# A change to a kernel

A Trainium2 kernel in raw Bass. Each change is traced through the code before it is run; then its result is given, and at the end why.

## The inputs

From the reference program:

~~~python
D_MODEL = 1024
BATCH = 1
SEQ = 512
DEPTH = 2
DEC_BATCH = 8
DEC_SEQ = 1
PAST_LEN = 1024
PAGE_SIZE = 128
N_HEADS = 16
HEAD_DIM = D_MODEL // N_HEADS
N_KV_HEADS = 4
GROUP = N_HEADS // N_KV_HEADS
ROPE_FRACTION = 4
ROPE_THETA = 500000.0
N_IDX_HEADS = 8
IDX_DIM = 64
TOPK_MAX = 256
D_FF = 2816
CONV_W = 3
Q_BLOCK = 128
N_MIXERS = 2
N_A_LAYERS = (DEPTH + 1) // 2
N_B_LAYERS = DEPTH // 2
EPS = 1e-6
FORGET_BIAS_MEAN = 4.0
QKV_COLS = (N_HEADS + 2 * N_KV_HEADS) * HEAD_DIM
IN_A_COLS = QKV_COLS + N_IDX_HEADS * IDX_DIM + IDX_DIM + N_IDX_HEADS
IN_B_COLS = QKV_COLS + N_HEADS
A_SPLITS = (N_HEADS * HEAD_DIM, (N_HEADS + N_KV_HEADS) * HEAD_DIM, QKV_COLS,
            QKV_COLS + N_IDX_HEADS * IDX_DIM, QKV_COLS + N_IDX_HEADS * IDX_DIM + IDX_DIM)
B_SPLITS = (N_HEADS * HEAD_DIM, (N_HEADS + N_KV_HEADS) * HEAD_DIM, QKV_COLS)
kernel_name = 'hybrid_dsa_fox_convffn_adaln_step'
~~~

The reference program's inputs, by name, type and shape:

~~~text
x_prompt: float32 [1, 512, 1024]
x_sample: float32 [8, 1, 1024]
cache_k_a: float32 [1, 80, 128, 4, 64]
cache_v_a: float32 [1, 80, 128, 4, 64]
cache_kidx_a: float32 [1, 80, 128, 64]
cache_k_b: float32 [1, 80, 128, 4, 64]
cache_v_b: float32 [1, 80, 128, 4, 64]
cache_logf_b: float32 [1, 80, 128, 16]
state_conv: float32 [2, 8, 2, 2816]
page_table: int32 [8, 8]
c_prompt: float32 [1, 1024]
c_sample: float32 [8, 1024]
w_ada: float32 [2, 1024, 6144]
b_ada: float32 [2, 6144]
g_mix: float32 [2, 1024]
g_ffn: float32 [2, 1024]
w_in_a: float32 [1, 1024, 2120]
w_o_a: float32 [1, 1024, 1024]
w_in_b: float32 [1, 1024, 1552]
b_f: float32 [1, 16]
w_o_b: float32 [1, 1024, 1024]
w_up: float32 [2, 1024, 5632]
conv_w: float32 [2, 3, 2816]
conv_b: float32 [2, 2816]
w_down: float32 [2, 2816, 1024]
g_final: float32 [1024]
~~~

## The kernel

This version passes the check below. Parts that the changes do not touch are left out, as marked.

~~~python
from contextlib import ExitStack
import numpy as np
import concourse.bass as bass
from concourse import mybir
F32 = mybir.dt.float32
F32R = mybir.dt.float32r
I32 = mybir.dt.int32
ALU = mybir.AluOpType
ACT = mybir.ActivationFunctionType
AX = mybir.AxisListType
ds = bass.ds
P = 128
D = 1024
SEQ = 512
NS = 8
TOK = SEQ + NS
HT = TOK // 2
KC = D // P
NH, NKV, HD = 16, 4, 64
# ... lines 20 to 22 left out
NPG = PAST // PAGE
# ... lines 24 to 32 left out
QT = SEQ // P
# ... lines 34 to 38 left out
NADA = 6 * D // P
# ... lines 40 to 130 left out
def build(nc, I, O):
    with ExitStack() as ctx:
# ... lines 133 to 135 left out
        def S(name):
            if name not in sems:
                sems[name] = ctx.enter_context(nc.semaphore(name))
            return sems[name]
        ps = ctx.enter_context(nc.psum_tensor("ps", [P, 8, 512], F32))
        def pair(p, rows=P, lo=0):
            return ps[lo:lo + rows, 2 * p:2 * p + 2, 0:HT]
# ... lines 143 to 146 left out
        ones = sb("ones", [P, P])
        zeros = sb("zeros", [P, P])
        epsc = sb("epsc", [P, 1])
# ... lines 150 to 153 left out
        xT = sb("xT", [P, KC, TOK])
# ... lines 155 to 169 left out
        sq = sb("sq", [P, 2, TOK])
        rt = sb("rt", [P, TOK])
# ... lines 172 to 176 left out
        A_N = 19900
        arena = sb("arena", [P, A_N])
        at = [0]
# ... lines 180 to 186 left out
        hT = arena[:, A_N - KC * TOK:A_N].rearrange("p (k t) -> p k t", k=KC)
        xload = part(QT * D, 0).rearrange("p (t d) -> p t d", t=QT)
        xsload = part(D)
        cload = part(D)
# ... lines 191 to 242 left out
        at[0] = A_N - KC * TOK
# ... lines 244 to 259 left out
        ytok = part(2 * D, 0).rearrange("p (b d) -> p b d", b=2)
        ysam = part(D)
        def v520(a):
            return a.rearrange("p (a t) -> p a t", a=2)
# ... lines 264 to 274 left out
        def panel_view(s, cols=PC):
            return ring[:, s, :].rearrange("p (k c) -> p k c", c=PC)[:, :, 0:cols]
# ... lines 277 to 286 left out
        def pages_view(s, cols):
            return ring[:, s, 0:NPG * cols].rearrange("p (j c) -> p j c", c=cols)
        class Chain:
            n = 0
            def __init__(self, eng):
                self.eng = eng
            def link(self, ins):
                Chain.n += 1
                ins.then_inc(S("dve_step"), 1)
                self.eng.wait_ge(S("dve_step"), Chain.n)
# ... lines 297 to 303 left out
        def phase_end(eng, me):
            phase_n[me] += 1
            eng.drain().then_inc(S(f"phase_{me}"), 1)
            for e in ENG:
                if e != me:
                    eng.wait_ge(S(f"phase_{e}"), phase_n[me])
        def settle(dve, n=0):
            dve.memset(scrap[0:1, n:n + 1], 0.0)
        def load_panel(sp, sec, i, j, w, k0, nk, c0, cols=PC):
            s = slot_free(sp, sec, i, j)
            src = w.rearrange("(k p) c -> p k c", p=P)[:, k0:k0 + nk, ds(c0, cols)]
            sp.dma_start(panel_view(s, cols)[:, 0:nk, :], src).then_inc(S(f"ring_full{s}"), 16)
        def load_x(eng, t):
            eng.dma_start(xload[:, t, :], I["x_prompt"][0][t * P:t * P + P, :]).then_inc(S(f"in_x{t}"), 16)
# ... lines 318 to 322 left out
        def gather_rows(pool, out, cache, b):
            rows = cache.rearrange("g (u n) c -> (g u) (n c)", n=NPG)
            return pool.indirect_dma_start(out=out, out_offset=None, in_=rows,
# ... lines 326 to 330 left out
        def _(sp):
# ... lines 332 to 346 left out
            for j, (c0, cols) in enumerate(((NH * HD, PC), (NH * HD + PC, PC), (IK0, 72), (IQ0, PC), (IQ0 + PC, PC))):
                load_panel(sp, "head0", 0, j, wa, 0, KC, c0, cols)
# ... lines 349 to 369 left out
                            for x in range(j - 1, j + 1):
                                load_panel(sp, "ada1", i, x, I["w_ada"][1], 0, KC, (i * 4 + (NUP + 2 + x - NADA // 2)) * PC)
                with sp.Fori(0, 2) as i:
                    for j in range(6):
                        load_panel(sp, f"dn{l}", i, j, I["w_down"][l], *GROUPS[j // 2], (i * 2 + j % 2) * PC)
        def split_high(act, sec, i, j, h, nk=HK, cols=PC):
            s, _, full = fill(sec, i, j)
            if h == 0:
                act.wait_ge(S(full_name(sec, s)), full)
            act.wait_ge(S("w_used"), half_no(sec, i, j, h) + 1)
            act.activation(wH[:, h, 0:nk, 0:cols], panel_view(s)[:, HK * h:HK * h + nk, 0:cols], ACT.Copy).then_inc(S("w_hi"), 1)
        def split_low(eng, sec, i, j, h, nk=HK, cols=PC, sem="w_lo"):
            s, _, _ = fill(sec, i, j)
            eng.wait_ge(S("w_hi"), half_no(sec, i, j, h) + 1)
            eng.tensor_tensor(wL[:, h, 0:nk, 0:cols], panel_view(s)[:, HK * h:HK * h + nk, 0:cols],
                              wH[:, h, 0:nk, 0:cols].bitcast(F32), ALU.subtract).then_inc(S(sem), 1)
        def half_ready(pe, sec, i, j, h):
            s, _, _ = fill(sec, i, j)
            pe.wait_ge(S("w_lo"), half_no(sec, i, j, h) + 1)
            if h == 1:
                pe.sem_inc(S(f"ring_free{s}"), 1)
        def mm_tile(pe, h, t, p, k0, nk, first, last, wait=None):
            for kc in range(nk):
                if wait is not None:
                    wait(k0 + kc)
                for n, (w, mov) in enumerate(((wH, hH), (wH, hL), (wL, hH))):
                    for half in range(2):
                        ins = pe.matmul(ps[:, 2 * p + half, 0:HT], w[:, h, kc, t * P:t * P + P],
                                        mov[:, k0 + kc, half * HT:half * HT + HT],
                                        start=(first and kc == 0 and n == 0), stop=(last and kc == nk - 1 and n == 2))
            return ins
        def mm_half(pe, h, pairs, k0, nk, first, last, wait=None, mid=None):
            for t, p in enumerate(pairs):
                ins = mm_tile(pe, h, t, p, k0, nk, first, last, wait if t == 0 else None)
                if t == 0 and mid is not None:
                    ins.then_inc(S(mid), 1)
            ins.then_inc(S("w_used"), 1)
        def mm_panel(pe, sec, i, j, pairs, wait=None):
            for h in range(2):
                half_ready(pe, sec, i, j, h)
                mm_half(pe, h, pairs, HK * h, HK, h == 0, h == 1, wait)
        def ada_panel(pe, sec, i, j, bank):
            s = panel_ready(pe, sec, i, j)
            for kc in range(KC):
                q = 32 * (kc % 4)
                ins = pe.matmul(ps[q:q + 32, bank, 0:PC], cT[:, kc, :], panel_view(s)[:, kc, :], start=(kc < 4), stop=(kc >= 4))
            panel_used(ins, s)
        early_rows = kmore[:, 0:2 * PC].rearrange("p (b c) -> p b c", b=2)
        early_taps = rt[:, 0:FC * NS].rearrange("p (k c) -> p k c", k=FC)
        def ada_turn(pe, n, x, bank, rows=sq):
            pe.wait_ge(S("ad_row"), n + 1)
            for m in range(2):
                c = CC * m
                ins = pe.matmul(ps[:, bank, c:c + CC], rows[:, x % 2, m * P:m * P + P], const[:, K_SUM:K_SUM + CC], start=True, stop=True)
            ins.then_inc(S("ad_turn"), 1)
        def ada_row(act, sec, i, j, x, bank, rows=sq):
            s, before, _ = fill(sec, i, j)
            act.wait_ge(S(f"ring_free{s}"), before + 1)
            act.activation(rows[:, x % 2, 0:PC], ps[:, bank, 0:PC], ACT.Copy).then_inc(S("ad_row"), 1)
        def ada_result(act, n, bank):
            act.wait_ge(S("ad_turn"), n + 1)
            for m in range(2):
                mt, c = n * 2 + m, CC * m
                ins = act.activation(ada[:, ds(mt, 1), :].rearrange("p o c -> p (o c)"), ps[:, bank, c:c + CC], ACT.Identity,
                                     bias=badaT[:, ds(mt, 1)])
            ins.then_inc(S("ad_out"), 1)
        def pe_ada(pe, sec, panels, n0):
            per = len(RING[sec][0])
            for x in range(panels + 1):
                if x < panels:
                    ada_panel(pe, sec, x // per, x % per, x % 4)
                if x >= 1:
                    ada_turn(pe, n0 + x - 1, x - 1, 4 + (x - 1) % 4)
        def act_ada(act, sec, panels, n0):
            per = len(RING[sec][0])
            for x in range(panels + 1):
                if x < panels:
                    if x >= 2:
                        act.wait_ge(S("ad_turn"), n0 + x - 1)
                    ada_row(act, sec, x // per, x % per, x, x % 4)
# ... lines 450 to 455 stand in the diff
            elif n:
                eng.wait_ge(S(f"dn{n // 2 - 1}_free"), 4 + kc + 1)
# ... lines 458 to 466 stand in the diff
        def add_rows(pe, rows, first, last):
            for half in range(2):
                ins = pe.matmul(ps[:, half, 0:HT], ones[:, :], rows[:, half * HT:half * HT + HT], start=first, stop=last)
            return ins
        def summed(n, kc):
            return KC + 2 * (n - 1) + kc - 5 if n else kc + 1
        def act_square(act, n, kc):
            if n == 0 and kc >= 2:
                act.wait_ge(S("rms_sum"), summed(0, kc - 2))
            if n and kc >= 3:
                act.wait_ge(S("rms_acc"), 5 * (n - 1) + kc - 2)
            x_done(act, n, kc)
            out = rt[:, :] if n and kc == 0 else sq[:, kc % 2, :]
            act.activation(out, xT[:, kc, :], ACT.Square).then_inc(S("rms_sq"), 1)
        def act_rms(act, n):
            for kc in range(KC):
                if n in NEXT and kc == KC - 2:
                    for h in range(2):
                        split_high(act, NEXT[n], 0, 0, h)
                act_square(act, n, kc)
            act_root(act, n)
# ... lines 488 to 503 stand in the diff
                    act.wait_ge(S("rms_t"), n * KC + kc + 1)
                    if kc == 0:
                        act.wait_ge(S("rms_mod"), n + 1)
                    act.activation(hT[:, kc, 0:SEQ], hT[:, kc, 0:SEQ], ACT.Identity, bias=shift[:, kc, 0:1], scale=modA[:, kc, 0:1])\
                        .then_inc(S("rms_v"), 1)
                if kc >= 1:
                    act.wait_ge(S("rms_v"), n * KC + kc)
                    act.wait_ge(S("rms_s"), n * KC + kc)
                    act.activation(hH[:, kc - 1, :], hT[:, kc - 1, :], ACT.Copy).then_inc(S("rms_hi"), 1)
        def pool_rms(pool, n):
            for kc in range(1, KC - 2):
                pool.wait_ge(S("rms_sq"), n * KC + kc + 1)
                pool.tensor_tensor(rt[:, :], rt[:, :], sq[:, kc % 2, :], ALU.add).then_inc(S("rms_acc"), 1)
                pool.wait_ge(S("rms_acc"), 5 * (n - 1) + kc)
        def pool_mod(pool, n, shift):
            pool.wait_ge(S("rms_mod"), n + 1)
            for kc in range(KC):
                hs = hT[:, kc, SEQ:TOK]
                pool.wait_ge(S("rms_t"), n * KC + kc + 1)
                in_turn(pool, pool.tensor_tensor(hs, hs, modA[:, kc, 1:CC], ALU.mult))
                pool.tensor_tensor(hs, hs, shift[:, kc, 1:CC], ALU.add).then_inc(S("rms_s"), 1)
        def dve_gain(dve, n, scale, gain):
            dve.scalar_tensor_tensor(out=modA[:, :, :], in0=scale, scalar=1.0, in1=gain.unsqueeze(2).to_broadcast([P, KC, CC]),
                                     op0=ALU.add, op1=ALU.mult).then_inc(S("rms_mod"), 1)
        def dve_mod(dve, n):
            for kc in range(KC + 2):
                if n and kc < KC:
                    normed(dve, n, kc)
                if kc >= 2:
                    dve.wait_ge(S("rms_hi"), n * KC + kc - 1)
                    dve.tensor_tensor(hL[:, kc - 2, :], hT[:, kc - 2, :], hH[:, kc - 2, :].bitcast(F32), ALU.subtract)\
                        .then_inc(S("rms_lo"), 1)
        def split_input(pe, n):
            return lambda kc: pe.wait_ge(S("rms_lo"), n * KC + kc + 1)
        TILES = [[(0, 0, P, "k"), (0, P, P, "k"), (1, 0, P, "v"), (1, P, P, "v"), (2, 0, 72, "ikw"),
                  (3, 0, P, "iq"), (3, P, P, "iq"), (4, 0, P, "iq"), (4, P, P, "iq")],
                 [(0, 0, P, "k"), (0, P, P, "k"), (1, 0, P, "v"), (1, P, P, "v")]]
        def tiles_in(l, pn):
            return sum(1 for tile in TILES[l] if tile[0] == pn)
        def last_in(l, t):
            return t + 1 == len(TILES[l]) or TILES[l][t + 1][1] == 0
        def head_cols(l, pn):
            return 72 if l == 0 and pn == 2 else PC
        def rotates(l, t):
            return l == 0 and TILES[l][t][3] != "v"
        def turned(l, t):
            return TILES[l][t][3] != "iq"
        def copied(l, t):
            return TILES[l][t][3] in ("k", "ikw")
        def upto(test, l, t):
            return sum(1 for u in range(t + 1) if test(l, u))
        def src_of(l, t):
            return (fm if rotates(l, t) else raw)[:, t % 3, :]
        def pe_fdots(pe):
            s = panel_ready(pe, "fg1", 0, 0)
            for k0 in (0, 4):
                for half in range(2):
                    for q in range(4):
                        ins = pe.matmul(ps[32 * q:32 * q + 32, 6 + half, 0:HT], panel_view(s)[:, k0 + q, 0:32],
                                        hT[:, k0 + q, half * HT:half * HT + HT], start=(k0 == 0), stop=(k0 == 4))
            ins.then_inc(S("gate_pe"), 1)
            pe.sem_inc(S(f"ring_free{s}"), 1)
        def pe_fsum(pe):
            pe.wait_ge(S("fg_raw"), 1)
            pick = const[:, K_SUM + NH:K_SUM + 2 * NH]
            for q in range(QT):
                pe.matmul(ps[:, 5, q * NH:q * NH + NH], fgraw[:, q * P:q * P + P], pick, start=True, stop=True)
            pe.matmul(ps[0:NS, 5, QT * NH:QT * NH + NH], fgraw[:, SEQ:TOK], pick, start=True, stop=True).then_inc(S("gate_pe"), 1)
        def pe_past(pe):
            slot, before, _ = fill("logf", 0, 0)
            pe.wait_ge(S(f"ring_free{slot}"), before + 1)
            pe.wait_ge(S("gate_dve"), 1)
            for n in range(NPG):
                ins = pe.transpose(ps[:, 4 + n // 4, (n % 4) * P:(n % 4) * P + P], cs[:, n * P:n * P + P], ident)
            ins.then_inc(S("gate_pe"), 1)
        def pe_cum(pe):
            pe.wait_ge(S("hd1_raw"), 3)
            pe.wait_ge(S("gate_dve"), 2)
            for kb in range(QT):
                ins = pe.matmul(ps[HD:HD + NH, 0, kb * P:SEQ], lf[:, kb, :], const[:, K_TRI + 384:K_TRI + 384 + SEQ - kb * P],
# ... lines 584 to 592 left out
        def act_gate(act):
            z, e = zf.rearrange("p (t h) -> p t h", t=5), zg.rearrange("p (t h) -> p t h", t=5)
            act.wait_ge(S("gate_pe"), 1)
            act.activation(v520(fgraw), pair(3), ACT.Copy).then_inc(S("fg_raw"), 1)
# ... lines 597 to 599 left out
            act.activation(e, e, ACT.Exp, scale=-1.0).then_inc(S("lf_act"), 1)
            act.wait_ge(S("lf_act"), 2)
            act.activation(e, e, ACT.Ln, bias=ones[:, 0:1]).then_inc(S("lf_act"), 1)
        def act_cum(act):
            act.wait_ge(S("gate_pe"), 4)
            for g in range(NKV):
                act.activation(kaug[HD:HD + NH, g, 0:SEQ], ps[HD:HD + NH, 0, :], ACT.Copy, scale=const[HD:HD + NH, K_HG + g:K_HG + g + 1])
# ... lines 607 to 610 left out
        def dve_gate(dve):
# ... lines 612 to 617 left out
            dve.tensor_tensor(z[:, 0:QT, :], ps[:, 5, 0:QT * NH].rearrange("p (t h) -> p t h", t=QT),
                              bfb[:, :].unsqueeze(1).to_broadcast([P, QT, NH]), ALU.add)
            dve.tensor_tensor(zf[0:NS, QT * NH:5 * NH], ps[0:NS, 5, QT * NH:5 * NH], bfb[0:NS, :], ALU.add).then_inc(S("gate_dve"), 1)
# ... lines 621 to 623 left out
            dve.tensor_tensor(lgx[0:NS, :].rearrange("p (b h) -> p b h", h=NH), const[0:NS, K_E16:K_E16 + P].rearrange("p (b h) -> p b h", h=NH),
                              lf[0:NS, QT, :].unsqueeze(1).to_broadcast([NS, NS, NH]), ALU.mult).then_inc(S("gate_dve"), 1)
            dve.wait_ge(S("gate_pe"), 4)
            dve.tensor_copy(ckS[HD:HD + NH, :], ps[HD:HD + NH, 0, :]).then_inc(S("gate_dve"), 1)
        def dve_cum(dve):
# ... lines 629 to 632 left out
            dve.tensor_reduce(lfT[:, PAST:PAST + 1], ps[:, 1, P:P + NS], AX.X, ALU.add).then_inc(S("lf_past"), 1)
            dve.wait_ge(S("lf_past"), 2)
            ch.link(dve.tensor_tensor_scan(cs, lfT, lfT, 0.0, ALU.add, ALU.bypass))
            dve.tensor_scalar(biasS, cs[:, 0:PAST], cs[:, PAST:PAST + 1], -1.0 / SCALE, ALU.subtract, ALU.mult)
        def pe_head(pe, l):
            tag, sec = f"hd{l}", f"head{l}"
            T = TILES[l]
            for t in range(len(T) + 2):
# ... lines 641 to 652 left out
                if 0 <= u < len(T) and rotates(l, u):
# ... lines 654 to 656 left out
                    rows = min(T[u][2], P) if T[u][3] != "ikw" else HD
                    for half in range(2):
                        ins = pe.matmul(ps[0:rows, 4 + half, 0:HT], swap[0:rows, 0:rows],
                                        raw[0:rows, u % 3, half * HT:half * HT + HT], start=True, stop=True)
                    ins.then_inc(S(f"{tag}_rot"), 1)
                u = t - 2
                if 0 <= u < len(T) and turned(l, u):
                    rows = T[u][2]
# ... lines 665 to 670 left out
                    src = src_of(l, u)
                    for q in range(QT):
                        pe.transpose(ps[:, 6, q * P:q * P + rows], src[0:rows, q * P:q * P + P], ident[0:rows, 0:rows])
                    pe.transpose(ps[0:NS, 7, 0:rows], src[0:rows, SEQ:TOK], ident[0:rows, 0:rows]).then_inc(S(f"{tag}_tr"), 1)
# ... lines 675 to 681 left out
        def act_head(act, l):
            tag = f"hd{l}"
            T = TILES[l]
            def tok_major(t):
                rows, kind = T[t][2], T[t][3]
                act.wait_ge(S(f"{tag}_tr"), upto(turned, l, t))
                src = ps[:, 6, :].rearrange("p (q c) -> p q c", q=QT)[:, :, 0:rows]
                big, new, c0 = {"k": (ktok, knew, P * (t % 2)), "v": (Vt, vnew, P * (t % 2)), "ikw": (ikw, ikws, 0)}[kind]
                act.activation(big[:, 0:QT, c0:c0 + rows], src, ACT.Copy)
                act.activation(new[0:NS, c0:c0 + rows], ps[0:NS, 7, 0:rows], ACT.Copy).then_inc(S(f"{tag}_tok"), 1)
            def keep(src, new, name, n, sem):
                act.wait_ge(S(f"{tag}_tok"), n)
                act.dma_start(O[f"{name}_{'ab'[l]}_p"].rearrange("(t p) c -> p t c", p=P), src).then_inc(S(sem), 16)
                act.dma_start(O[f"{name}_{'ab'[l]}_s"], new[0:NS, :]).then_inc(S(sem), 16)
            sec = f"head{l}"
            for t in range(len(T) + 2):
                if t < len(T):
                    pn, m0, rows, _ = T[t]
# ... lines 700 to 712 left out
                    act.activation(v520(raw[0:rows, t % 3, :]), pair(t % 2, rows), ACT.Copy).then_inc(S(f"{tag}_raw"), 1)
# ... lines 714 to 736 left out
        def dve_head(dve, l):
            tag = f"hd{l}"
            T = TILES[l]
            ch = Chain(dve)
            for t in range(len(T)):
# ... lines 742 to 747 left out
                rows = HD if T[t][3] == "ikw" else P
# ... lines 749 to 751 left out
                dve.tensor_tensor(sq[0:rows, 0, :], raw[0:rows, t % 3, :], const[0:rows, K_COS:K_COS + TOK], ALU.mult)
                dve.wait_ge(S(f"{tag}_rot"), upto(rotates, l, t))
                ch.link(dve.tensor_tensor(v520(sq[0:rows, 1, :]), pair(2, rows), v520(const[0:rows, K_SIN:K_SIN + TOK]), ALU.mult))
# ... lines 755 to 760 left out
                out = iqN[:, t - 5, :] if T[t][3] == "iq" else fm[0:rows, t % 3, :]
                dve.tensor_tensor(out, sq[0:rows, 0, :], sq[0:rows, 1, :], ALU.add).then_inc(S(f"{tag}_fm"), 1)
# ... lines 763 to 774 left out
        def pool_head(pool, l):
            tag = f"hd{l}"
            T = TILES[l]
            for t in range(len(T)):
# ... lines 779 to 784 left out
                src, kind = src_of(l, t), T[t][3]
                if kind == "k":
                    in_turn(pool, pool.tensor_copy(kaug[0:HD, 2 * t, :], src[0:HD, :]))
                    in_turn(pool, pool.tensor_copy(kaug[0:HD, 2 * t + 1, :], src[HD:P, :]))
                    ins = pool.tensor_copy(knT[:, t, :], src[:, SEQ:TOK])
                else:
                    in_turn(pool, pool.tensor_copy(ikT[0:HD, :], src[0:HD, :]))
                    ins = pool.tensor_copy(ikT[HD:P, :], src[0:HD, :])
# ... lines 793 to 906 left out
        def dve_score(dve):
            ch = Chain(dve)
            dve.tensor_tensor(iwx[0:NS, :].rearrange("p (b h) -> p b h", h=NIH), const[0:NS, K_E8:K_E8 + 64].rearrange("p (b h) -> p b h", h=NIH),
                              ikws[0:NS, HD:72].unsqueeze(1).to_broadcast([NS, NS, NIH]), ALU.mult).then_inc(S("sk_iwx"), 1)
            for u in range(3 * NIH):
# ... lines 912 to 915 left out
                if h == 0:
                    ins = dve.tensor_scalar(sc[:, qt - 1, 0:w], x, iw, None, ALU.mult)
                else:
                    ins = dve.scalar_tensor_tensor(out=sc[:, qt - 1, 0:w], in0=x, scalar=iw, in1=sc[:, qt - 1, 0:w], op0=ALU.mult, op1=ALU.add)
                ins.then_inc(S("sc_acc"), 1)
                dve.wait_ge(S("sc_acc"), u + 1)
                if h == NIH - 1:
                    ch.link(dve.tensor_tensor(sc[:, qt - 1, 0:w], sc[:, qt - 1, 0:w], const[:, K_CAU + SEQ - w:K_CAU + SEQ], ALU.add))
        def dve_topk(dve):
            ch = Chain(dve)
            dve.tensor_copy(maskP[:, 0, 0:P], const[:, K_CAU + SEQ - P:K_CAU + SEQ])
            for qt in range(1, QT):
# ... lines 928 to 932 left out
                dve.tensor_scalar(maskP[:, qt, 0:w], sc[:, qt - 1, 0:w], 0.5 * TAKEN, NEG, ALU.is_gt, ALU.mult)
# ... lines 934 to 1030 left out
        def act_raw(act, l, i, n, t):
# ... lines 1032 to 1036 left out
            act.activation(v520(raw2[:, t, :]), pair(QPAIR), ACT.Copy).then_inc(S("at_raw"), 1)
# ... lines 1038 to 1040 left out
        def to_qst(eng, copy, l, n, t):
            eng.wait_ge(S("at_s"), n * NU + 1)
            eng.wait_ge(S("at_qall"), n + 1)
            copy(qst[0:HD, 2 * t, :], raw2[0:HD, t, :])
            copy(qst[0:HD, 2 * t + 1, :], raw2[HD:P, t, :]).then_inc(S("at_q"), 1)
        def act_attn(act, l):
# ... lines 1047 to 1053 left out
            def units(n, nxt):
                for u in range(NU + 2):
                    if u < NU:
# ... lines 1057 to 1060 left out
                        act.activation(Pr[:, u % 2, 0:w], Sm[:, u % 2, 0:w], ACT.Exp, bias=nm[:, u:u + 1],
# ... lines 1062 to 1089 left out
        def dve_attn(dve, l):
            n0 = l * NKV
            def rope(n, t):
                dve.wait_ge(S("at_raw"), n * 2 + (t + 1))
                dve.tensor_tensor(sq[:, 0, :], raw2[:, t, :], const[:, K_COS:K_COS + TOK], ALU.mult).then_inc(S("at_rp"), 1)
                dve.wait_ge(S("at_rot"), n * 2 + (t + 1))
                dve.tensor_tensor(v520(sq[:, 1, :]), pair(QPAIR), v520(const[:, K_SIN:K_SIN + TOK]), ALU.mult).then_inc(S("at_pair"), 1)
                dve.wait_ge(S("at_rp"), n * 2 + (t + 1))
                dve.wait_ge(S("at_pair"), n * 2 + (t + 2))
                dve.tensor_tensor(raw2[:, t, :], sq[:, 0, :], sq[:, 1, :], ALU.add).then_inc(S("at_rope"), 1)
# ... lines 1100 to 1104 left out
            def outputs(g, n, qt):
                dve.wait_ge(S("at_o"), n * NU + (qt * GR + GR))
                dve.reciprocal(rl[:, qt * GR:qt * GR + GR], lsum[:, qt * GR:qt * GR + GR]).then_inc(S("at_rl"), 1)
                dve.wait_ge(S("at_rl"), n * QT + (qt + 1))
                dve.tensor_tensor(On[:, qt % 2, :].rearrange("p (h d) -> p h d", h=GR),
                                  ps[:, 4, 0:PC].rearrange("p (h d) -> p h d", h=GR),
                                  rl[:, qt * GR:qt * GR + GR].unsqueeze(2).to_broadcast([P, GR, HD]), ALU.mult)\
# ... lines 1112 to 1116 left out
            def units(g, n, nxt):
                for u in range(NU + 4):
# ... lines 1119 to 1121 left out
                    if u < NU:
# ... lines 1123 to 1129 left out
                        dve.tensor_tensor_reduce(Sm[:, u % 2, 0:w], ps[:, u % 2, 0:w], mask, SCALE, -3e38, ALU.add, ALU.max, mx[:, u:u + 1])\
                            .then_inc(S("at_sm"), 1)
                        dve.wait_ge(S("at_sm"), n * NU + (u + 1))
                        if l == 0:
                            dve.tensor_scalar(nm[:, u:u + 1], mx[:, u:u + 1], -1.0, None, ALU.mult).then_inc(S("at_nm"), 1)
                        else:
                            c = cq[:, qt, ds(g * GR + hh, 1)]
                            dve.tensor_tensor(mx[:, u:u + 1], mx[:, u:u + 1], c, ALU.add).then_inc(S("at_mc"), 1)
# ... lines 1138 to 1165 left out
            if l == 0:
                assert 4 * NU == 2 * NSEL_S // 8
                dve.wait_ge(S("tk_step"), 1 + 4 * NU)
                dve.tensor_scalar(scs[0:NS, :], scs[0:NS, :], 0.5 * TAKEN, NEG, ALU.is_gt, ALU.mult)
# ... lines 1170 to 1255 left out
        def keys(eng, copy, l, m):
            eng.wait_ge(S("sp_kbt"), m + 1 + 16 * l)
            eng.wait_ge(S("sp_qkb"), m // 4 + 1 + 4 * l)
            copy(vmore[:, m % 4 * 512:m % 4 * 512 + 512], ps[:, KB_BANKS[m % 6], :]).then_inc(S(f"sp_kb{m % 2}"), 1)
        def act_samp(act, l):
# ... lines 1261 to 1265 left out
            act.activation(Pb.rearrange("p (a c) -> p a c", a=2), ps[:, 4:6, :], ACT.Exp, bias=ssm[:, 2:3], scale=SCALE,
                           accum_out=ssm[:, 3:4]).then_inc(S("sp_e"), 1)
            act.activation(ssm[:, 4:5], ssm[:, 0:1], ACT.Exp, bias=ssm[:, 2:3], scale=SCALE).then_inc(S("sp_e"), 1)
# ... lines 1269 to 1282 left out
        def o_low(dve, l, n, cols):
            k = slice(0, KC) if n == 2 else slice(HK * n, HK * n + HK)
            dve.wait_ge(S("o_hi"), 3 * l + n + 1)
            dve.tensor_tensor(hL[:, k, cols], OT[:, k, cols], hH[:, k, cols].bitcast(F32), ALU.subtract).then_inc(S("o_lo"), 1)
        def dve_samp(dve, l):
# ... lines 1288 to 1291 left out
            ch.link(dve.tensor_tensor_reduce(ssm[:, 8:16], ps[:, 6, 0:NS], diag16, 1.0, 0.0, ALU.mult, ALU.add, ssm[:, 0:1]))
            if l == 0:
                ch.link(dve.tensor_tensor(ssm[:, 0:1], ssm[:, 0:1], ps[:, 6, 16:17], ALU.add))
            ch.link(dve.tensor_reduce(ssm[:, 1:2], ps[:, 4:6, :], AX.XY, ALU.max))
            ch.link(dve.tensor_tensor(ssm[:, 1:2], ssm[:, 1:2], ssm[:, 0:1], ALU.max))
            dve.tensor_scalar(ssm[:, 2:3], ssm[:, 1:2], -SCALE, None, ALU.mult).then_inc(S("sp_nm"), 1)
            dve.wait_ge(S("sp_e"), 2 + 2 * l)
            dve.tensor_scalar(pnx, diag16, ssm[:, 4:5], None, ALU.mult).then_inc(S("sp_pb"), 1)
            dve.wait_ge(S("sp_ptr"), 1 + 2 * l)
            dve.tensor_copy(PTs[:, 4:8, :].rearrange("p j c -> p (j c)"), ps[:, 1, :]).then_inc(S("sp_pts"), 1)
            ch.link(dve.tensor_tensor(ssm[:, 3:4], ssm[:, 3:4], ssm[:, 4:5], ALU.add))
            ch.link(dve.reciprocal(ssm[:, 5:6], ssm[:, 3:4]))
            dve.tensor_tensor(ssm[:, 6:7], ssm[:, 5:6], const[:, K_LOW:K_LOW + 1], ALU.mult)
            ch.link(dve.tensor_tensor(ssm[:, 7:8], ssm[:, 5:6], const[:, K_UPP:K_UPP + 1], ALU.mult))
# ... lines 1306 to 1308 left out
            ch.link(dve.tensor_scalar(ovs, ps[:, 7, 0:PC], ssm[:, 6:7], None, ALU.mult))
            dve.scalar_tensor_tensor(out=ovs, in0=ps[:, 7, PC:2 * PC], scalar=ssm[:, 7:8], in1=ovs, op0=ALU.mult, op1=ALU.add)\
# ... lines 1311 to 1319 left out
        def residual(dve, ch, l, chunk, m, p, gate=None):
            row, x = ada[:, l * NADA + chunk * KC + m, :], xT[:, m, :]
            dve.scalar_tensor_tensor(out=x[:, 0:HT], in0=ps[:, 2 * p, 0:HT], scalar=row[:, 0:1], in1=x[:, 0:HT], op0=ALU.mult, op1=ALU.add)
            dve.scalar_tensor_tensor(out=x[:, HT:SEQ], in0=ps[:, 2 * p + 1, 0:SEQ - HT], scalar=row[:, 0:1], in1=x[:, HT:SEQ],
                                     op0=ALU.mult, op1=ALU.add)
            ch(dve.tensor_tensor(tmp8[:, :], ps[:, 2 * p + 1, SEQ - HT:HT], row[:, 1:CC], ALU.mult))
            return dve.tensor_tensor(x[:, SEQ:TOK], x[:, SEQ:TOK], tmp8[:, :], ALU.add)
# ... lines 1327 to 1390 left out
        def act_up(act, l):
            tag = f"up{l}"
            def out(f, t):
# ... lines 1394 to 1397 left out
                act.activation(v520(aS[:, t, 2:2 + TOK]), pair(2 * t), ACT.Copy).then_inc(S("up_afree"), 1)
                act.wait_ge(S("up_afree"), f + (l * FC + 3))
                cw = cwT[:, fr, :].rearrange("p o c -> p (o c)")
                act.activation(cvA[:, t, 0:SEQ], aS[:, t, 0:SEQ], ACT.Identity, scale=cw[:, 20 * l + 16:20 * l + 17],
                               bias=cw[:, 20 * l + 19:20 * l + 20]).then_inc(S("up_c1"), 1)
# ... lines 1403 to 1434 left out
        def dve_up(dve, l):
            tag = f"up{l}"
            def conv(f, t):
# ... lines 1438 to 1441 left out
                dve.scalar_tensor_tensor(out=cvA[:, t, 0:SEQ], in0=aS[:, t, 1:SEQ + 1], scalar=w1, in1=cvA[:, t, 0:SEQ],
                                         op0=ALU.mult, op1=ALU.add).then_inc(S("up_c2"), 1)
                dve.scalar_tensor_tensor(out=cvA[:, t, SEQ:TOK], in0=aS[:, t, SEQ + 2:TOK + 2], scalar=w2,
                                         in1=cs0[:, l, fr, :].rearrange("p o c -> p (o c)"), op0=ALU.mult, op1=ALU.add)
                dve.wait_ge(S("up_c2"), l * FC + f + 1)
                dve.scalar_tensor_tensor(out=cvA[:, t, 0:SEQ], in0=aS[:, t, 2:SEQ + 2], scalar=w2, in1=cvA[:, t, 0:SEQ],
                                         op0=ALU.mult, op1=ALU.add).then_inc(S("up_c3"), 1)
            def gates(done, k):
                dve.wait_ge(S("w_used"), done)
                for t in range(2):
                    f = k * 2 + t
                    dve.wait_ge(S("up_silu"), l * FC + f + 1)
                    dve.tensor_tensor(v520(gT[:, ds(f, 1), :].rearrange("p o t -> p (o t)")), pair(2 * t + 1), v520(cvA[:, t, :]), ALU.mult)\
# ... lines 1455 to 1542 left out
        def dve_taps(dve, ch):
            dve.wait_ge(S("pr_cwe"), 2)
            for l in range(DEPTH):
# ... lines 1546 to 1550 left out
                ch.link(dve.tensor_tensor(cs0[:, l, :, :], st0, tap(16), ALU.mult))
                ch.link(dve.tensor_tensor(u, st1, tap(17), ALU.mult))
                ch.link(dve.tensor_tensor(cs0[:, l, :, :], cs0[:, l, :, :], u, ALU.add))
                ch.link(dve.tensor_tensor(cs0[:, l, :, :], cs0[:, l, :, :], tap(19), ALU.add))
        FIN_GROUPS = 2 * QT + 2
        @block.tensor
        def _(pe):
# ... lines 1558 to 1575 left out
            for x in range(9):
                for kc in (2 * x, 2 * x + 1):
                    if kc < KC:
                        pe_row(pe, 0, kc)
# ... lines 1580 to 1594 left out
            for l in range(DEPTH):
                if l == 1:
                    pe.wait_ge(S("rms_rt"), 3)
# ... lines 1598 to 1613 left out
            for n in range(FIN_GROUPS):
# ... lines 1615 to 1617 left out
                for k in range(4):
                    if t < QT:
                        ins = pe.transpose(ps[:, n % 4, k * P:k * P + P], hT[:, 4 * half + k, t * P:t * P + P], ident)
                    else:
                        ins = pe.transpose(ps[0:NS, n % 4, k * P:k * P + P], hT[:, 4 * half + k, SEQ:TOK], ident)
# ... lines 1623 to 1625 left out
        def _(act):
# ... lines 1627 to 1640 left out
            for n in range(2 * QT):
                t, h = n // 2, n % 2
                act.wait_ge(S("pr_x"), n + 1)
                act.activation(xT[:, 4 * h:4 * h + 4, t * P:t * P + P], ps[:, 6 + h, :].rearrange("p (k c) -> p k c", k=4), ACT.Copy).then_inc(S("pr_xe"), 1)
            act.wait_ge(S("pr_x"), 2 * QT + 1)
            act.activation(xT[:, :, SEQ:TOK], ps[:, 4, 208:272].rearrange("p (k c) -> p k c", k=KC), ACT.Copy).then_inc(S("pr_xe"), 1)
# ... lines 1647 to 1689 left out
            for kc in range(KC):
                act.wait_ge(S("rms_t"), 4 * KC + kc + 1)
                act.activation(hT[:, kc, :], hT[:, kc, :], ACT.Identity, scale=vT[:, 32 + kc:33 + kc])
# ... lines 1693 to 1712 left out
        def _(dve):
            ch = Chain(dve)
            dve.memset(epsc[:, :], EPS)
            dve.memset(ones[:, :], 1.0)
# ... lines 1717 to 1721 left out
            dve.tensor_scalar(idx[:, :], ps[:, 4, 272:272 + NS], 16.0, const[:, K_B16:K_B16 + 1], ALU.mult, ALU.add)
# ... lines 1723 to 1759 left out
        def _(pool):
# ... lines 1761 to 1763 left out
            for l in range(DEPTH):
                base = l * NADA
                if l == 1:
                    pool.wait_ge(S("rms_ri"), 3)
# ... lines 1768 to 1834 left out
_OUTS = [("y_p", (SEQ, D), (1, SEQ, D)), ("y_s", (NS, D), (NS, 1, D)),
# ... lines 1836 to 1847 left out
    arrays, I, O = {}, {}, {}
# ... lines 1849 to 1851 left out
        I[name] = nc.dram_tensor(f"in_{name}", a.shape, mybir.dt.from_np(a.dtype), kind="ExternalInput").ap()
# ... lines 1853 to 1865 left out
~~~

## The check

Each version is built for the chip and then run in the instruction-level simulator with its race detector on. The run must end, and the outputs must be finite and agree with the reference within bounds. A version can fail by a data race, a semaphore race, a deadlock, NaN or inf, wrong values, a read of memory that it has not written, or a refusal by the build. The simulator fills memory that was never written with NaN and refuses most reads of bytes that still belong to an earlier tile. The race detector takes semaphore waits and drains, with what follows from them, as order. Queue order serves between TensorE's matmuls and transposes, except in the row-tile case below; on another engine it does not order a compute instruction's write after an earlier compute instruction's read, whatever the distance. It also counts as data races, when nothing orders them, two engines on one PSUM bank and 32-partition quadrant, reads included; two matmuls from different row tiles of one tiling mode into one bank and quadrant; and two Pool instructions in which different Q7 cores both read or both write the same 16 partitions, the cores being counted from each operand's start partition. A wait on an engine's compute instruction covers its earlier compute instructions. Most reads of SBUF or PSUM bytes last written under another tensor's name are refused, padding included.

## Change 1, to the kernel above

~~~diff
--- before.py
+++ after.py
@@ -450,6 +450,7 @@
                 if x >= 1:
                     ada_result(act, n0 + x - 1, 4 + (x - 1) % 4)
         NEXT = {1: "up0h", 2: "head1", 3: "up1h"}
+        FOLD = TOK // 4
         def x_done(eng, n, kc):
             if n % 2 == 1:
                 eng.wait_ge(S(f"o{n // 2}_res"), kc + 1)
@@ -458,9 +459,26 @@
         def pe_rms(pe, n):
             x_done(pe, n, 4)
             pe.wait_ge(S("rms_acc"), 5 * n)
-            add_rows(pe, rt, True, False)
+            add = fold_rows if n in NEXT else add_rows
+            add(pe, rt, True, False)
             for kc in range(KC - 2, KC):
-                pe_row(pe, n, kc)
+                pe.wait_ge(S("rms_sq"), n * KC + kc + 1)
+                add(pe, sq[:, kc % 2, :], False, kc == KC - 1).then_inc(S("rms_sum"), 1)
+            if n in NEXT:
+                pe_unfold(pe, n)
+        def fold_rows(pe, rows, first, last):
+            for g in range(4):
+                ins = pe.matmul(ps[32 * g:32 * g + 32, 0, 0:FOLD], ones[:, 0:32], rows[:, FOLD * g:FOLD * g + FOLD], start=first, stop=last)
+            return ins
+        def pe_unfold(pe, n):
+            pe.wait_ge(S("rms_ri"), n + 1)
+            for x in range(2):
+                for g in (x, 2 + x):
+                    ins = pe.matmul(ps[:, 6 + g // 2, FOLD * x:FOLD * x + FOLD], ones[32 * g:32 * g + 1, :], rt[32 * g:32 * g + 1, 0:FOLD],
+                                    start=True, stop=True)
+                ins.then_inc(S("rms_row"), 1)
+                if x == 0:
+                    pe.wait_ge(S("rms_row"), 2 * n - 1)
         def pe_row(pe, n, kc):
             pe.wait_ge(S("rms_sq"), n * KC + kc + 1)
             add_rows(pe, sq[:, kc % 2, :], kc == 0, kc == KC - 1).then_inc(S("rms_sum"), 1)
@@ -488,16 +506,24 @@
         def act_root(act, n):
             act.activation(scrap2[0:1, :], epsc[0:1, :], ACT.Sqrt)
             act.wait_ge(S("rms_sum"), summed(n, KC - 1))
-            act.activation(v520(rt[:, :]), pair(0), ACT.Sqrt, bias=epsc[:, 0:1], scale=1.0 / D).then_inc(S("rms_rt"), 1)
+            out, src = (rt[:, 0:FOLD], ps[:, 0, 0:FOLD]) if n in NEXT else (v520(rt[:, :]), pair(0))
+            act.activation(out, src, ACT.Sqrt, bias=epsc[:, 0:1], scale=1.0 / D).then_inc(S("rms_rt"), 1)
         def dve_rms(dve, n):
             if n in NEXT:
                 for h in range(2):
                     split_low(dve, NEXT[n], 0, 0, h)
             dve.wait_ge(S("rms_rt"), n + 1)
-            dve.reciprocal(rt[:, :], rt[:, :]).then_inc(S("rms_ri"), 1)
+            cols = FOLD if n in NEXT else TOK
+            dve.reciprocal(rt[:, 0:cols], rt[:, 0:cols]).then_inc(S("rms_ri"), 1)
             dve.wait_ge(S("rms_ri"), n + 1)
+            if n in NEXT:
+                dve.wait_ge(S("rms_row"), 2 * n)
         def normed(eng, n, kc):
-            eng.tensor_tensor(hT[:, kc, :], xT[:, kc, :], rt[:, :], ALU.mult).then_inc(S("rms_t"), 1)
+            if n in NEXT:
+                ins = eng.tensor_tensor(v520(hT[:, kc, :]), v520(xT[:, kc, :]), pair(3), ALU.mult)
+            else:
+                ins = eng.tensor_tensor(hT[:, kc, :], xT[:, kc, :], rt[:, :], ALU.mult)
+            ins.then_inc(S("rms_t"), 1)
         def act_mod(act, n, shift):
             for kc in range(KC + 1):
                 if kc < KC:
~~~

### Trace

1. Hunks in order.
 - `FOLD = TOK // 4` = 520 // 4 = 130.
 - `pe_rms` picks `fold_rows` for n in {1, 2, 3}, else `add_rows`. It spells out the last two rows with the same `rms_sq` wait and `rms_sum` increment, then calls `pe_unfold`.
 - `fold_rows`: four matmuls into bank 0, columns 0:130, partitions 32g to 32g+31.
 - `pe_unfold`: waits on `rms_ri`, writes banks 6 and 7, uses the new semaphore `rms_row`.
 - `act_root`: for folded n it reads bank 0 columns 0:130 and writes `rt[:, 0:130]`.
 - `dve_rms`: reciprocal of 130 columns, then a wait on `rms_row`.
 - `normed`: for folded n it reads `pair(3)` in place of `rt`.

2. Is `fold_rows` legal, and does it accumulate properly? The stationary operand `ones[:, 0:32]` has K = 128 and M = 32, and the moving operand is 130 columns of fp32. The output starts at partition 0, 32, 64 or 96, the column-tile starts that the Trainium skill allows for TensorE tiling. All four tiles span every row, so they are column tiles, which may share a bank on disjoint partitions. `start` is true only for the `rt` pass. The skill's PSUM page puts the clearing at bank × written quadrant, so group g=1 clears quadrant 1 only and group 0 keeps its bits. Passes 6 and 7 then add. All 32 partitions of quadrant g hold the sums of tokens 130g to 130g+129.

3. Do the `rms_sum` counts still hold? n=0 gives 8 increments and each later n gives 2, from the two trips over kc = 6, 7. For n=1, `summed(1, 7)` = 8 + 0 + 7 - 5 = 10 = 8 + 2. For n=3 it is 14 = 8 + 6. The increment sits on the g=3 matmul, the last of its pass, so the count covers the other three.

4. Could the square root overwrite `rt` while TensorE still reads its 520-column sum? The `rt` pass precedes the pass with the awaited increment, and a wait covers earlier instructions. Pool's last write of `rt` is behind `pe.wait_ge(S("rms_acc"), 5 * n)`. Columns 130:520 of `rt` keep old sums, and none of the printed folded lines reads them afterwards.

5. `act_root` shapes: `rt[:, 0:FOLD]` and `ps[:, 0, 0:FOLD]` are both [128, 130]. All four quadrants of bank 0 were written, so no NaN enters. The reciprocal covers the same 130 columns in place, behind `rms_rt`.

6. Does the unfold put tokens where `pair(3)` expects them?
 - x=0: g=0 goes to bank 6 columns 0:130; g=2 to bank 7 columns 0:130.
 - x=1: g=1 goes to bank 6 columns 130:260; g=3 to bank 7 columns 130:260.

 `v520` splits 520 into 2 × 260, so index a=0 is tokens 0..259 in bank 6 and a=1 is 260..519 in bank 7. g=1 carries tokens 130..259 and g=3 carries 390..519. The mapping agrees, and HT = 260 is fully written. K = 1 with weight 1.0 reproduces each reciprocal on all 128 partitions.

7. Row tiles: operands at partitions 0, 32, 64 and 96 with K = 1 sit in different row tiles. Do two share a bank without order? Within x=0 the banks are 6 and 7; within x=1 likewise. Bank 6 receives g=0, then g=1. Between them stands `pe.wait_ge(S("rms_row"), 2 * n - 1)`. Counts: n=1 waits for 1 after its first increment; n=2 for 3 after 2 + 1; n=3 for 5 after 4 + 1. The increment is on g=2, which covers g=0. The later `start=True` clears bits in bank 6 but leaves g=0's data, and nothing accumulates there.

8. Does DVE read too soon? `dve.wait_ge(S("rms_row"), 2 * n)` is 2, 4, 6, the total after x=1 of each n. TensorE is the only printed incrementer, so each value has one source. The unfold reads `rt` after `rms_ri` ≥ n+1, so it sees the reciprocal.

9. A cycle? TensorE waits for DVE's reciprocal; DVE waits for ScalarE's root; the root waits for `rms_sum`, issued before the unfold. `split_low` needs `w_hi`, from the `split_high` calls ahead of ScalarE's final squares. DVE's added wait needs only the unfold. The order of `dve_cum` against `dve_rms(2)` is not printed: a DVE wait on TensorE work placed after `pe_rms(2)` but before the reciprocal would close a cycle. No printed line shows that placement.

10. Earlier users of banks 6 and 7: for odd n, ScalarE's squares of all eight chunks wait for `o{n//2}_res` up to 8, and for n=2 the `dn0_free` count reaches 12. Those squares lead through `rms_sum`, `rms_rt` and `rms_ri` to the unfold, so the residual reads are ordered before it. The other bank traffic of those phases is left out.

11. Later users: may matmuls overwrite `pair(3)` while DVE is still at chunks 4..7? In `head1`, `act_head` reads `pair(t % 2)`, so the first tiles use banks 0 to 3. The transposes into 6 and 7 follow a panel whose h=1 half waits for `rms_lo` at kc=7, after the last `normed`. For the up phase, `act_up` takes `pair(2 * t)` and the gates `pair(2 * t + 1)`. A half with h=0 waits only for chunks 0..3, so a first panel on pairs 1 and 3 would race. The convolution's input comes first in the dataflow, which suggests pairs 0 and 2 first, but the calls are left out. If so, pair 3 starts after panel 0's h=1 wait for all eight chunks.

12. `normed` now has one PSUM input and one SBUF input, legal for VectorE. Would Pool ever run it folded? `dve_mod` runs every chunk for nonzero n on DVE; n=0 keeps the `rt` branch. The final norm, n=4, keeps `add_rows`, 520 columns and `rt`.

13. The next write of `rt`, `act_square(n+1, 0)`, waits in `x_done` for a residual that depends on the normalized input, hence on the unfold.

14. No printed line yields a fault. The riskiest access is the DVE read of banks 6 and 7 during `normed`: `dve.wait_ge(S("rms_row"), 2 * n)` closes its start, and `split_input` on all eight chunks closes its end. The unprinted pair order in the up phase and the place of `dve_cum` remain as doubt. The forecast is a pass.

Verdict before the run: it passes the check (chance of passing: 77 in 100).

### Result

The version passed the check. It also gave the right result on a Trainium2 chip.

## Why change 1 passed

A near version failed with a data race:

~~~text
PsumBankConflict: PSUM bank conflict (core 0): PE WRITE(ps) and the earlier PE WRITE(ps) both use PSUM bank 6, partitions 0-31, and nothing orders them: the earlier instruction is PE instruction #2428 and engine PE is only synchronized with PE instructions through #2427. PSUM collision: two Tensor Engine matmuls from different row tiles (stationary operands at SBUF partitions 0 and 32, tiling mode 32x128) write the same PSUM bank quadrant (partitions 0-127 and 0-127) without ordering. The PE array runs different row tiles of one tiling mode concurrently; on trn2 this is NRT error 1004 (PSUM_COLLISION) at 4 or more fp32 columns per matmul and silently wrong sums at 1-2 columns.
[cut]
~~~

From that version to this one:

~~~diff
--- before.py
+++ after.py
@@ -473,8 +473,11 @@
         def pe_unfold(pe, n):
             pe.wait_ge(S("rms_ri"), n + 1)
-            for g in range(4):
-                ins = pe.matmul(ps[:, 6 + g // 2, g % 2 * FOLD:g % 2 * FOLD + FOLD], ones[32 * g:32 * g + 1, :], rt[32 * g:32 * g + 1, 0:FOLD],
-                                start=True, stop=True)
-            ins.then_inc(S("rms_row"), 1)
+            for x in range(2):
+                for g in (x, 2 + x):
+                    ins = pe.matmul(ps[:, 6 + g // 2, FOLD * x:FOLD * x + FOLD], ones[32 * g:32 * g + 1, :], rt[32 * g:32 * g + 1, 0:FOLD],
+                                    start=True, stop=True)
+                ins.then_inc(S("rms_row"), 1)
+                if x == 0:
+                    pe.wait_ge(S("rms_row"), 2 * n - 1)
         def pe_row(pe, n, kc):
             pe.wait_ge(S("rms_sq"), n * KC + kc + 1)
@@ -515,8 +518,11 @@
             dve.wait_ge(S("rms_ri"), n + 1)
             if n in NEXT:
-                dve.wait_ge(S("rms_row"), n)
+                dve.wait_ge(S("rms_row"), 2 * n)
         def normed(eng, n, kc):
-            row = pair(3) if n in NEXT else v520(rt[:, :])
-            eng.tensor_tensor(v520(hT[:, kc, :]), v520(xT[:, kc, :]), row, ALU.mult).then_inc(S("rms_t"), 1)
+            if n in NEXT:
+                ins = eng.tensor_tensor(v520(hT[:, kc, :]), v520(xT[:, kc, :]), pair(3), ALU.mult)
+            else:
+                ins = eng.tensor_tensor(hT[:, kc, :], xT[:, kc, :], rt[:, :], ALU.mult)
+            ins.then_inc(S("rms_t"), 1)
         def act_mod(act, n, shift):
             for kc in range(KC + 1):
~~~

The place that could most easily have broken is `pe_unfold`. Its four one-row matmuls take operands at partitions 0, 32, 64 and 96, so they are different row tiles, and two of them write each of banks 6 and 7. Queue order between TensorE instructions does not serve where two row tiles of one tiling mode write one bank and quadrant.

The passing loop pairs `for g in (x, 2 + x)`, so the two matmuls of one trip go to different banks. Between the trips stands `pe.wait_ge(S("rms_row"), 2 * n - 1)`, met by the increment on g=2. A wait covers earlier instructions, so g=0 is complete before g=1 writes bank 6, and g=2 before g=3 writes bank 7.

The near version ran `for g in range(4)` with one increment after the loop and no wait inside. There g=0 and g=1 wrote bank 6 back to back. The message names that pair: bank 6, stationary operands at partitions 0 and 32, PE synchronized only through #2427 while the earlier write is #2428.

The rule comes from the check, the message and the Trainium skill's PSUM page. DVE's threshold rose from `n` to `2 * n` because each unfold now increments twice. The `normed` rewrite in the same diff has no part in that message.

The trace in hindsight. The forecast was right, and step 7 decided it: it found the row tiles, the shared bank and the wait between the trips, with counts 1, 3, 5 that recount correctly. Step 8's totals 2, 4, 6 also hold. No step's conclusion is false, but step 10 says too broadly that the other bank traffic is left out: the printed `dve_samp` reads banks 6 and 7, and the printed `pe_fdots`, which step 11 passes over, writes them.

Steps 9, 10 and 11 rested on left-out lines: the place of `dve_cum`, the order of other users of banks 6 and 7, and the pair order in the up phase. Step 11's "which suggests pairs 0 and 2 first" was a guess. The pass shows that neither a cycle nor a conflict there was reported in this build; it does not show which unprinted line prevents it. The chip run gave the right result as well.

To carry over. When a change issues matmuls of one tiling mode whose stationary operands start at different partition quadrants into one PSUM bank and quadrant, look for a semaphore wait or an explicit drain between them, since TensorE queue order does not order such a pair; where it is a wait, recount every threshold on its semaphore.
